# A change to a kernel

A Trainium2 kernel in Tile for eight cores. Each change is traced through the code before it is run; then its result is given, and at the end why.

## The inputs

From the reference program:

~~~python
D_MODEL = 1024
BATCH = 1
SEQ = 1024
DEPTH = 1
GRID_W = 64
CTX_LEN = 256
D_HYENA = D_MODEL // 2
SHORT_CONV = 3
FILTER_BANDS = 16
FILTER_EMB = 1 + 2 * FILTER_BANDS
FILTER_ORDER = 64
DECAY_TARGET = 1e-2
FAST_DECAY_PCT = 0.3
SLOW_DECAY_PCT = 1.5
HEAD_DIM = 64
D_ATTN = D_MODEL // 2
N_HEADS = D_ATTN // HEAD_DIM
N_KV_HEADS = N_HEADS // 4
GQA_GROUP = N_HEADS // N_KV_HEADS
D_KV = N_KV_HEADS * HEAD_DIM
WINDOW = 128
BLOCK = 128
NB_SIDE = WINDOW // BLOCK
KEYS_PER_BLOCK = (2 * NB_SIDE + 1) * BLOCK
ROPE_BASE = 10000.0
NEG_INF = -1e30
N_BRANCHES = 2
IN_SPLITS = (3 * D_HYENA, 3 * D_HYENA + D_ATTN, 3 * D_HYENA + D_ATTN + D_KV, 3 * D_HYENA + D_ATTN + 2 * D_KV)
IN_COLS = IN_SPLITS[-1] + N_BRANCHES * D_MODEL
N_GROUPS = 4
EXPERTS_PER_GROUP = 4
N_EXPERTS = N_GROUPS * EXPERTS_PER_GROUP
TOP_K = 2
D_EXPERT = D_MODEL // 4
LN_EPS = 1e-5
DEEPNORM_ALPHA = (2.0 * DEPTH) ** 0.25
DEEPNORM_BETA = (8.0 * DEPTH) ** -0.25
~~~

The reference program's inputs, by name, type and shape, before any split over the cores:

~~~text
x: bfloat16 [1, 1024, 1024]
c: bfloat16 [1, 1024]
ctx: bfloat16 [1, 256, 1024]
c_ctx: bfloat16 [1024]
ada_w: bfloat16 [1, 1024, 6144]
ada_b: bfloat16 [1, 6144]
w_in: bfloat16 [1, 1024, 4352]
hy_conv_w: bfloat16 [1, 3, 1, 1536]
hy_conv_b: bfloat16 [1, 1536]
hy_w1: bfloat16 [1, 33, 64]
hy_b1: bfloat16 [1, 64]
hy_w2: bfloat16 [1, 64, 64]
hy_b2: bfloat16 [1, 64]
hy_w3: bfloat16 [1, 64, 64]
hy_b3: bfloat16 [1, 64]
hy_w4: bfloat16 [1, 64, 1024]
hy_freq: bfloat16 [1, 64]
hy_bias: bfloat16 [1, 512]
attn_sinks: bfloat16 [1, 8]
w_branch_hy: bfloat16 [1, 512, 1024]
w_branch_attn: bfloat16 [1, 512, 1024]
w_out: bfloat16 [1, 1024, 1024]
ln1_g: bfloat16 [1, 1024]
ln1_b: bfloat16 [1, 1024]
w_group: bfloat16 [1, 1024, 4]
b_group: bfloat16 [1, 4]
w_router: bfloat16 [1, 1024, 16]
b_router: bfloat16 [1, 16]
w_gate_e: bfloat16 [1, 16, 1024, 256]
w_up_e: bfloat16 [1, 16, 1024, 256]
w_down_e: bfloat16 [1, 16, 256, 1024]
ln2_g: bfloat16 [1, 1024]
ln2_b: bfloat16 [1, 1024]
~~~

## The kernel

This version passes the check below. Parts that the changes do not touch are left out, as marked.

~~~python
import math
import ml_dtypes
import numpy as np
import concourse.bass as bass
from concourse import mybir
F32 = mybir.dt.float32
BF = mybir.dt.bfloat16
ACT = mybir.ActivationFunctionType
ALU = mybir.AluOpType
AX = mybir.AxisListType
GROUPS = [list(range(8))]
ALPHA = 2.0 ** 0.25
EPS = 1e-5
L = 1024
NEG = -1e30
def _tables():
    bf = ml_dtypes.bfloat16
    t = {}
    i = np.arange(L, dtype=np.float64)
    ang = np.pi * np.outer(2 * i + 1, 2 * i + 1) / 4096.0
    t["ctab"] = np.cos(ang).astype(bf)
    phi = np.pi * (i + 0.5) / 2048.0
# ... lines 23 to 38 left out
    col = np.tile(np.arange(64), 16)
    ra = np.concatenate([row[:, None] * inv, col[:, None] * inv], -1)
    ra = np.tile(np.repeat(ra.T, 2, axis=0), (2, 1))
# ... lines 42 to 61 left out
    return t
def input_shard_spec():
    a = ("core_a", "core_b", "hbm")
    return {
        "x": (None, a, None),
        "ctx": (None, a, None),
        "w_gate_e": (None, a, None, None),
        "w_up_e": (None, a, None, None),
        "w_down_e": (None, a, None, None),
    }
def kernel(tc, ins, outs):
# ... lines 73 to 75 left out
    V, S, G, PE, SY = nc.vector, nc.scalar, nc.gpsimd, nc.tensor, nc.sync
    def gather(out, in_, stream, pattern="R p f -> S p R f", **kw):
        with tc.collective(replica_groups=GROUPS, shared_outs=[out], sems=1, stream=stream) as cc:
            inc = cc.remote_dma_broadcast_einops(out, in_, remote_sem=cc.sems[0], **(kw or {"repeat": pattern}))
            cc.wait_inc(cc.sems[0], inc, acquire=[out])
    with tc.sbuf_pool(name="cpool", bufs=1) as cp, tc.sbuf_pool(name="work", bufs=2) as wp, \
            tc.psum_pool(name="ps", bufs=4) as pp, tc.tile_pool(name="dr", bufs=1, space=bass.MemoryType.DRAM) as dp:
        def sb(shape, dt=BF, name=None, tag=None):
            return cp.tile(shape, dt, name=name, tag=tag or name)
        def bank(dt=F32):
            return pp.tile([128, 512 if dt == F32 else 1024], dt, name="bank", tag="bank")
        adaw = ins["ada_w"][0].rearrange("(p k) n -> p k n", k=8)
        xs = sb([128, 1024], BF, "xs")
        S.dma_start(out=xs[:], in_=ins["x"][0])
        cs = sb([32, 1024], BF, "cs", "s2")
        S.dma_start(out=cs[:], in_=ins["ctx"][0])
        cin = sb([128, 8, 2], BF, "cin")
        SY.dma_start(out=cin[:, :, 0], in_=ins["c"][0].rearrange("(p k) -> p k", k=8))
        SY.dma_start(out=cin[:, :, 1], in_=ins["c_ctx"][:].rearrange("(p k) -> p k", k=8))
        adaA = sb([128, 8, 256], BF, "adaA", "q4")
        SY.dma_start(out=adaA[:], in_=adaw[:, :, bass.ds(pid * 256, 256)])
        adab = sb([1, 768], BF, "adab")
        SY.dma_start(out=adab[:, 0:256], in_=ins["ada_b"][:, bass.ds(pid * 256, 256)])
        cst = sb([128, 5, 128], BF, "cst")
        S.dma_start(out=cst[:], in_=tab["cst"][:])
        ident = cst[:, 0, :]
# ... lines 102 to 105 left out
        SY.dma_start(out=w1b[:], in_=ins["hy_w1"][0])
        zt = sb([97, 512], F32, "zt", "s3")
        SY.dma_start(out=zt[:], in_=tab["zt"][:])
# ... lines 109 to 112 left out
        SY.dma_start(out=w4[0:64], in_=ins["hy_w4"][0].rearrange("k (j c) -> k j c", j=2)[:, :, bass.ds(pid * 64, 64)])
# ... lines 114 to 121 left out
        for dst, off in cols[0:2]:
            SY.dma_start(out=dst, in_=win[:, :, bass.ds(off, 64)])
        def warm(n):
            pw = bank()
            for _ in range(n):
                PE.matmul(pw[:], ident, cst[:, 1:5, :].rearrange("p a b -> p (a b)"), start=True, stop=True)
# ... lines 128 to 142 left out
        def stats(srcs, n=128):
            st = wp.tile([128, 2, 6], F32, name="bnst", tag="bnst")
            for j in range(2):
                V.bn_stats(out=st[0:n, j, :], in_=srcs[j])
            mv = wp.tile([128, 2], F32, name="bnmv", tag="bnmv")
            V.bn_aggr(out=mv[0:n], in_=st[0:n])
            rs = wp.tile([128, 1], F32, name="bnrs", tag="bnrs")
            V.tensor_scalar(out=rs[0:n], in0=mv[0:n, 1:2], scalar1=EPS, scalar2=None, op0=ALU.add)
            G.tensor_tensor(out=rs[0:n], in0=rs[0:n], in1=mhalf[0:n], op=ALU.pow)
            return mv, rs
        def halves(t, n=128):
            return [t[0:n, 0:512], t[0:n, 512:1024]]
        with tc.manual_schedule(engines={mybir.EngineType.PE, mybir.EngineType.DVE, mybir.EngineType.Activation, mybir.EngineType.SP}):
# ... lines 156 to 184 left out
            wG = sb([128, 8, 2, 128], BF, "wG")
# ... lines 186 to 234 left out
            def layer(l, src):
                ps = bank()
                PE.matmul(ps[:], w1f[:] if l == 0 else w2f[:, l - 1, :], src[:], start=True, stop=True)
                a = wp.tile([128, 512], F32, name="fa", tag="w2a")
                V.tensor_scalar(out=a[:], in0=ps[:], scalar1=frq[:], scalar2=fbb[:, l:l + 1], op0=ALU.mult, op1=ALU.add)
                rr = wp.tile([128, 512], F32, name="fr", tag="w2b")
                V.tensor_scalar(out=rr[:], in0=a[:], scalar1=12582912.0, scalar2=12582912.0, op0=ALU.add, op1=ALU.subtract)
                V.tensor_tensor(out=a[:], in0=a[:], in1=rr[:], op=ALU.subtract)
                hdn = wp.tile([128, 512], F32 if l < 2 else BF, name="hdn", tag="hdn")
                S.activation(hdn[:], a[:], ACT.Sin, scale=2 * math.pi)
                return hdn
# ... lines 246 to 253 left out
            evk = [evs[k // 4][:].rearrange("p r (k t) -> p r k t", k=4)[:, :, k % 4, :] for k in range(8)]
            def modulated(k):
                o, i_, s1, s2 = hT[:, k, :].rearrange("p (r t) -> p r t", r=8), evk[k][:, :, 0:128], mod[:, 8 + k, 0:1], mod[:, k, 0:1]
                if k % 4 == 3:
                    S.activation(o, i_, ACT.Identity, bias=s2, scale=s1)
                else:
                    V.tensor_scalar(out=o, in0=i_, scalar1=s1, scalar2=s2, op0=ALU.mult, op1=ALU.add)
# ... lines 261 to 265 left out
            for k in range(8):
                G.tensor_scalar(out=hcT[:, k, :].rearrange("p (r t) -> p r t", r=8), in0=evk[k][:, :, 128:160],
                                scalar1=mod[:, 8 + k, 1:2], scalar2=mod[:, k, 1:2], op0=ALU.mult, op1=ALU.add)
            def proj(w):
                ps = [bank(), bank()]
                for k in range(8):
                    for n in range(2):
                        PE.matmul(ps[n][:], w[:, k, :], hT[:, k, 512 * n:512 * n + 512], start=(k == 0), stop=(k == 7))
                return ps
            def conv(dst, up, c, n):
                t = wp.tile([128, 1024], BF, name="cv", tag="w2b")
                V.tensor_scalar(out=t[0:n], in0=up[0:n, 1:1025], scalar1=c[0:n, 1:2], scalar2=c[0:n, 3:4], op0=ALU.mult, op1=ALU.add)
                V.scalar_tensor_tensor(out=t[0:n], in0=up[0:n, 0:1024], scalar=c[0:n, 0:1], in1=t[0:n], op0=ALU.mult, op1=ALU.add)
                V.scalar_tensor_tensor(out=dst, in0=up[0:n, 2:1026], scalar=c[0:n, 2:3], in1=t[0:n], op0=ALU.mult, op1=ALU.add)
# ... lines 280 to 348 left out
            def rope_(n):
                s_ = slice(512 * n, 512 * n + 512)
                psw = bank()
                PE.matmul(psw[:], cst[:, 1, :], qk[:, s_], start=True, stop=True)
                ta = wp.tile([128, 512], BF, name="ta", tag="xa", bufs=1)
                tb = wp.tile([128, 512], BF, name="tb", tag="xb", bufs=1)
                V.tensor_tensor(out=ta[:], in0=qk[:, s_], in1=rope[:, 0, s_], op=ALU.mult)
                V.tensor_tensor(out=tb[:], in0=psw[:], in1=rope[:, 1, s_], op=ALU.mult)
                V.tensor_tensor(out=rot[:, s_], in0=ta[:], in1=tb[:], op=ALU.add)
                V.tensor_copy(kk[:, s_], rot[64:128, s_])
            tho = sb([128, 8, 256], BF, "tho", "m8a")
            open_ = {}
            def gates(t, u):
                if u == 0:
                    open_[t] = bank()
                pg = open_[t]
                for k in range(8):
                    PE.matmul(pg[:, 256 * u:256 * u + 256], hT[:, k, 128 * (t + u):128 * (t + u) + 128],
                              wG[:, k].rearrange("p j c -> p (j c)"), start=(k == 0), stop=(k == 7))
                if u == 1:
                    S.activation(tho[:, t:t + 2, :], pg[:].rearrange("p (u c) -> p u c", u=2), ACT.Tanh, scale=0.5)
# ... lines 370 to 401 left out
            modd = dp.tile([1, 4096], F32, name="modd")
# ... lines 403 to 411 left out
            def dft(h):
                fp = pp.tile([128, 4, 4, 64], F32, name="fp", tag="sp", bufs=2)
                for kc in range(4):
                    for t in range(8):
                        PE.matmul(fp[:, kc].rearrange("p a c -> p (a c)"), ctab[h][:, t, 128 * kc:128 * kc + 128],
                                  R4[:, t].rearrange("p a c -> p (a c)"), start=(t == 0), stop=(t == 7))
                return fp
            def spectrum(h, fp):
# ... lines 420 to 423 left out
                Hr = wp.tile(sh3, BF, name="Hr", tag="Hr")
                Hi = wp.tile(sh3, BF, name="Hi", tag="Hi")
                t1, t2, t3, t4 = (wp.tile(sh3, F32, name=f"t{i}", tag=f"t{i}", bufs=1) for i in range(4))
# ... lines 427 to 435 left out
                m = [wp.tile(sh3, BF, name=f"m{i}", tag=f"m{i}") for i in range(4)]
# ... lines 437 to 441 left out
                V.tensor_tensor(out=Yz[:, 4 * h:4 * h + 4], in0=m[2][:], in1=m[3][:], op=ALU.subtract)
            def inverse():
                py = [bank(), bank()]
                for kc in range(8):
                    for j, yy in enumerate((Yr, Yz)):
                        for n in range(2):
                            mv_ = ctab[n][:, kc, :] if j == 0 else ctab[1 - n][:, kc, ::-1]
                            PE.matmul(py[n][64 * n:64 * n + 64, :], yy[:, kc, :], mv_, start=(j == 0 and kc == 0), stop=(j == 1 and kc == 7))
                V.tensor_tensor(out=Yc[64:128, 0:4, :], in0=py[0][0:64, :].rearrange("p (a b) -> p a b", b=128),
                                in1=x0l[:].rearrange("p (a b) -> p a b", b=128), op=ALU.mult)
                V.tensor_tensor(out=Yc[64:128, 4:8, :], in0=py[1][64:128, :].rearrange("p (a b) -> p a b", b=128),
                                in1=vx0[64:128, 512:1024].rearrange("p (a b) -> p a b", b=128), op=ALU.mult)
            st = {}
            def blocks(n):
                return [n] + ([n - 1] if n > 0 else []) + ([n + 1] if n < 7 else [])
            def smm(n):
                q = rot[0:64, 128 * n:128 * n + 128]
                sp = pp.tile([128, 1024], F32, name="sp", tag="sp", bufs=2)
                PE.matmul(sp[:, 0:256], q, kc_[:], start=True, stop=True)
                for i, bl in enumerate(blocks(n)):
                    o = 256 + 128 * i
                    PE.matmul(sp[:, o:o + 128], q, kk[:, 128 * bl:128 * bl + 128], start=True, stop=(bl == n))
                    if bl != n:
                        PE.matmul(sp[:, o:o + 128], ident, cst[:, 2 if bl < n else 3, :], start=False, stop=True)
                st["s", n] = sp
            def smx(n):
                sp = st.pop(("s", n))
                nk = 256 + 128 * len(blocks(n))
                mx = wp.tile([128, 1], F32, name="mx", tag="mx")
                V.reduce_max(out=mx[:], in_=sp[:, 0:nk], axis=AX.X)
                nm = wp.tile([128, 1], F32, name="nm", tag="nm")
                V.tensor_scalar(out=nm[:], in0=mx[:], scalar1=-0.125, scalar2=nsink[:], op0=ALU.mult, op1=ALU.min)
                P = wp.tile([128, 640], BF, name="P", tag="P")
                sm = wp.tile([128, 2], F32, name="sm", tag="sm")
                S.activation(P[:, 0:nk], sp[:, 0:nk], ACT.Exp, bias=nm[:], scale=0.125, accum_out=sm[:, 0:1])
                S.activation(sm[:, 1:2], nm[:], ACT.Exp, bias=psink[:])
                st[n] = (P, sm, nk)
            def flip(n):
                P, sm, nk = st[n]
                den = wp.tile([128, 1], F32, name="den", tag="den")
                V.tensor_tensor(out=den[:], in0=sm[:, 0:1], in1=sm[:, 1:2], op=ALU.add)
                V.reciprocal(out=den[:], in_=den[:])
                Pn = wp.tile([128, 640], BF, name="Pn", tag="Pn")
                V.tensor_scalar(out=Pn[:, 0:nk], in0=P[:, 0:nk], scalar1=den[:], scalar2=None, op0=ALU.mult)
                ptp = bank(BF)
                for i in range(nk // 128):
                    PE.transpose(ptp[:, 128 * i:128 * i + 128], Pn[:, 128 * i:128 * i + 128], ident)
                PT = wp.tile([128, 640], BF, name="PT", tag="PT")
                S.copy(PT[:, 0:nk], ptp[:, 0:nk])
                st[n] = PT
            def values(n):
                PT = st.pop(n)
                if n % 4 == 0:
                    st["po"] = bank()
                po = st["po"]
                vals = [vc[:, 0, :], vc[:, 1, :]] + [va[:, bl, :] for bl in blocks(n)]
                for i, vv in enumerate(vals):
                    PE.matmul(po[0:64, 128 * (n % 4):128 * (n % 4) + 128], vv, PT[:, 128 * i:128 * i + 128], start=(i == 0), stop=(i == len(vals) - 1))
                if n % 4 == 3:
                    S.copy(Yc[0:64, n - 3:n + 1, :], po[0:64, :].rearrange("p (a b) -> p a b", b=128))
            f0 = dft(0)
            spectrum(0, f0)
# ... lines 504 to 513 left out
            inverse()
            wbo = sb([128, 2, 8, 1024], BF, "wbo_", "wbo")
            wb, wo = wbo[:, 0], wbo[:, 1]
            SY.dma_start(out=wb[64:128], in_=ins["w_branch_hy"][0].rearrange("(r c) n -> c r n", c=64))
            SY.dma_start(out=wb[0:64], in_=ins["w_branch_attn"][0].rearrange("(r c) n -> c r n", c=64))
            SY.dma_start(out=wo, in_=ins["w_out"][0].rearrange("(k p) n -> p k n", p=128))
            bcs = [sb([128, 2, 1024], F32, f"bc{h}", f"tc{h}") for h in range(2)]
            for h in range(2):
                SY.dma_start(out=bcs[h][:].rearrange("p a n -> p (a n)"), in_=modd[:, 2048 * h:2048 * h + 2048].to_broadcast([128, 2048]))
            g1b, sh2b, sc2b, g2b = bcs[0][:, 0, :], bcs[0][:, 1, :], bcs[1][:, 0, :], bcs[1][:, 1, :]
            g8 = sb([16, 128], BF, "g8")
            SY.dma_start(out=g8[0:8], in_=ins["ln1_g"][0].rearrange("(k p) -> k p", p=128))
            SY.dma_start(out=g8[8:16], in_=ins["ln1_b"][0].rearrange("(k p) -> k p", p=128))
            s8_ = sb([16, 128], F32, "s8_")
            SY.dma_start(out=s8_[:], in_=modd[0, 1024:3072].rearrange("(k p) -> k p", p=128))
            mg = sb([128, 1024], BF, "mg", "s11")
            mgT = sb([128, 8, 128], BF, "mgT", "s12")
            r4 = lambda ap: ap.rearrange("p (a b) -> p a b", b=128)
            we = sb([128, 2, 2, 8, 256], BF, "we", "ht")
            weg, weu = we[:, 0], we[:, 1]
            for e in range(2):
                SY.dma_start(out=weg[:, e], in_=ins["w_gate_e"][0, e].rearrange("(k p) f -> p k f", p=128))
                SY.dma_start(out=weu[:, e], in_=ins["w_up_e"][0, e].rearrange("(k p) f -> p k f", p=128))
            lnp = sb([128, 4, 1024], BF, "lnp", "m8a")
            for j, n in enumerate(["ln1_g", "ln1_b", "ln2_g", "ln2_b"]):
                SY.dma_start(out=lnp[:, j, :], in_=ins[n][:].to_broadcast([128, 1024]))
            g1h = sb([128, 1024], BF, "g1h", "s9")
            g2h = sb([128, 1024], BF, "g2h", "s8")
            fill = {0: (4, 1), 1: (6, 0), 2: (6, 1)}
            for n in range(8):
                if n < 6:
                    smm(n + 2)
                flip(n)
                if n < 6:
                    smx(n + 2)
                if n == 3:
                    S.activation(g1h[:], g1b, ACT.Copy, scale=0.5)
                    V.tensor_scalar(out=sc2b, in0=sc2b, scalar1=1.0, scalar2=None, op0=ALU.add)
                if n == 7:
                    S.copy(g2h[:], g2b)
                if n > 3:
                    V.tensor_tensor(out=wo[:, n - 4, :], in0=wo[:, n - 4, :], in1=g1h[:], op=ALU.mult)
                if n in fill:
                    gates(*fill[n])
                if n > 0:
                    values(n - 1)
            values(7)
        th = sb([128, 8, 2, 128], BF, "th", "big0")
        gather(th[:].rearrange("p r j c -> p r (j c)"), tho[:], "y", rearrange="R p S f -> S p R f")
        Ya = sb([128, 8, 128], BF, "Ya", "s13")
        gather(Ya[:], Yc[:], "x", rearrange="R p S f -> S p R f")
        with tc.manual_schedule(engines={mybir.EngineType.PE, mybir.EngineType.DVE}):
            lh = sb([128, 8, 3], F32, "lh")
            V.memset(lh[:, :, 2], 1.0)
            pgt = bank(BF)
            PE.transpose(pgt[:, 0:16], g8[:], cst[0:16, 0, 0:16])
            V.tensor_copy(lh[:, :, 0:2], pgt[:, 0:16].rearrange("p (a k) -> p k a", k=8))
            psc = bank()
            PE.transpose(psc[:, 0:16], s8_[:], idf[0:16, 0:16])
            sT = sb([128, 16], F32, "sT")
            V.tensor_copy(sT[:, 0:8], psc[:, 0:8])
            V.tensor_scalar(out=sT[:, 8:16], in0=psc[:, 8:16], scalar1=1.0, scalar2=None, op0=ALU.add)
            wm = sb([128, 8, 20], F32, "wm")
            V.tensor_tensor(out=wm[:], in0=wr[:], in1=sT[:, 8:16].unsqueeze(2).to_broadcast([128, 8, 20]), op=ALU.mult)
            wg = sb([128, 8, 20], F32, "wg")
            V.tensor_tensor(out=wg[:], in0=wm[:], in1=lh[:, :, 0:1].to_broadcast([128, 8, 20]), op=ALU.mult)
            prw = bank()
            for k in range(8):
                PE.matmul(prw[0:3, 0:20], lh[:, k, :], wm[:, k, :], start=(k == 0), stop=(k == 7))
            prs = bank()
            for k in range(8):
                PE.matmul(prs[0:1, 0:20], sT[:, k:k + 1], wr[:, k, :], start=(k == 0), stop=(k == 7))
            rows = sb([3, 20], F32, "rows")
            V.tensor_copy(rows[:], prw[0:3, 0:20])
            V.tensor_tensor(out=br[:], in0=br[:], in1=prs[0:1, 0:20], op=ALU.add)
            pco = bank()
            for j in range(3):
                PE.matmul(pco[:, 32 * j:32 * j + 20], idf[0:3, j:j + 1].to_broadcast([3, 128]), rows[:], start=True, stop=True)
            PE.matmul(pco[:, 96:116], onef[:], br[:], start=True, stop=True)
            rcc = sb([128, 4, 20], F32, "rcc")
            V.tensor_copy(rcc[:], pco[:, 0:128].rearrange("p (a b) -> p a b", b=32)[:, :, 0:20])
            for k in range(4, 8):
                V.tensor_tensor(out=wo[:, k, :], in0=wo[:, k, :], in1=g1h[:], op=ALU.mult)
            warm(6)
            br_ = []
            for n in range(2):
                s_ = slice(512 * n, 512 * n + 512)
                ph_, pa_ = bank(), bank()
                for r in range(8):
                    PE.matmul(ph_[:], Ya[64:128, r, :], wb[64:128, r, s_], start=(r == 0), stop=(r == 7))
                    PE.matmul(pa_[:], Ya[0:64, r, :], wb[0:64, r, s_], start=(r == 0), stop=(r == 7))
                br_.append((ph_, pa_))
            for n in range(2):
                s_ = slice(512 * n, 512 * n + 512)
                ph_, pa_ = br_[n]
                ma = wp.tile([128, 512], BF, name="ma", tag="xa", bufs=1)
                mb = wp.tile([128, 512], BF, name="mb", tag="xb", bufs=1)
                V.scalar_tensor_tensor(out=r4(ma[:]), in0=th[:, 4 * n:4 * n + 4, 0, :], scalar=1.0, in1=r4(ph_[:]), op0=ALU.add, op1=ALU.mult)
                V.scalar_tensor_tensor(out=r4(mb[:]), in0=th[:, 4 * n:4 * n + 4, 1, :], scalar=1.0, in1=r4(pa_[:]), op0=ALU.add, op1=ALU.mult)
                V.tensor_tensor(out=mg[:, s_], in0=ma[:], in1=mb[:], op=ALU.add)
            for n in range(2):
                for f in range(2):
                    V.tensor_tensor(out=wed[:, n, f, :], in0=wed[:, n, f, :], in1=g2h[:], op=ALU.mult)
            x1 = sb([128, 1024], F32, "x1", "x1")
            pxo = pp.tile([128, 2, 512], F32, name="pxo", tag="sp", bufs=2)
            for m in range(2):
                for j in range(2):
                    PE.matmul(pxo[:, m, :], cst2[:, 2 + j, :], xs[:, 512 * m:512 * m + 512], start=(j == 0), stop=False)
            for n in range(2):
                pmg = bank(BF)
                for k in range(4):
                    PE.transpose(pmg[:, 128 * k:128 * k + 128], mg[:, 512 * n + 128 * k:512 * n + 128 * k + 128], ident)
                S.copy(mgT[:, 4 * n:4 * n + 4, :], pmg[:, 0:512].rearrange("p (a b) -> p a b", b=128))
                if n == 0:
                    for k in range(4):
                        for m in range(2):
                            PE.matmul(pxo[:, m, :], mgT[:, k, :], wo[:, k, 512 * m:512 * m + 512], start=False, stop=False)
            for m in range(2):
                for k in range(4, 8):
                    PE.matmul(pxo[:, m, :], mgT[:, k, :], wo[:, k, 512 * m:512 * m + 512], start=False, stop=(k == 7))
        xp = sb([128, 1024], F32, "xp", "wG")
        x1T = sb([128, 8, 128], F32, "x1T", "q4")
        for n in range(2):
            S.copy(xp[:, 512 * n:512 * n + 512], pxo[:, n, :])
            pt2 = bank()
            for k in range(4):
                kk_ = 4 * n + k
                PE.transpose(pt2[:, 128 * k:128 * k + 128], xp[:, 128 * kk_:128 * kk_ + 128], idf[:])
            S.copy(x1T[:, 4 * n:4 * n + 4, :], pt2[:].rearrange("p (a b) -> p a b", b=128))
        pr = bank()
        for k in range(8):
            PE.matmul(pr[:, 0:20], x1T[:, k, :], wg[:, k, :], start=(k == 0), stop=(k == 7))
        done = []
        def norm_affine(dst, src_, mul, add):
            mv, rs = stats([src_[:, 0:512], src_[:, 512:1024]])
            done.extend([mv, rs])
            for n in range(2):
                s_ = slice(512 * n, 512 * n + 512)
                V.scalar_tensor_tensor(out=dst[:, s_], in0=src_[:, s_], scalar=mv[:, 0:1], in1=mul[:, s_], op0=ALU.subtract, op1=ALU.mult)
            for n in range(2):
                s_ = slice(512 * n, 512 * n + 512)
                V.scalar_tensor_tensor(out=dst[:, s_], in0=dst[:, s_], scalar=rs[:], in1=add[:, s_], op0=ALU.mult, op1=ALU.add)
        norm_affine(x1, pxo[:].rearrange("p a b -> p (a b)"), lnp[:, 0, :], lnp[:, 1, :])
        mv0, rs0 = done
        lt0 = sb([128, 20], F32, "lt0")
        V.scalar_tensor_tensor(out=lt0[:], in0=rcc[:, 0, :], scalar=mv0[:, 0:1], in1=pr[:, 0:20], op0=ALU.mult, op1=ALU.subtract)
        lt1 = sb([128, 20], F32, "lt1")
        V.scalar_tensor_tensor(out=lt1[:], in0=lt0[:], scalar=rs0[:], in1=rcc[:, 1, :], op0=ALU.mult, op1=ALU.subtract)
        mv, rs = stats(halves(x1))
        lt = sb([128, 20], F32, "lt")
        V.scalar_tensor_tensor(out=lt[:], in0=rcc[:, 2, :], scalar=mv[:, 0:1], in1=lt1[:], op0=ALU.mult, op1=ALU.add)
        nrs = sb([128, 1], F32, "nrs")
        V.tensor_scalar(out=nrs[:], in0=rs[:], scalar1=-1.0, scalar2=None, op0=ALU.mult)
        lg = sb([128, 20], F32, "lg")
        V.scalar_tensor_tensor(out=lg[:], in0=lt[:], scalar=nrs[:], in1=rcc[:, 3, :], op0=ALU.mult, op1=ALU.add)
        gm = sb([128, 1], F32, "gm")
        V.reduce_max(out=gm[:], in_=lg[:, 0:4], axis=AX.X)
        ohb = sb([128, 4], BF, "ohb")
        V.tensor_scalar(out=ohb[:], in0=lg[:, 0:4], scalar1=gm[:], scalar2=None, op0=ALU.is_ge)
        pps = bank()
        PE.matmul(pps[:, 0:4], cst2[:, 1, :], ohb[:], start=True, stop=True)
        PE.matmul(pps[0:1, 8:12], onesb[:, 0:1], ohb[:], start=True, stop=True)
        pmk = sb([128, 4], BF, "pmk")
        V.tensor_tensor(out=pmk[:], in0=pps[:, 0:4], in1=ohb[:], op=ALU.mult)
        perm = []
        for rd in range(2):
            pe_ = sb([128, 4, 64], BF, f"perm{rd}")
            V.tensor_tensor(out=pe_[:], in0=cst2[:, 0, 64 * rd:64 * rd + 64].unsqueeze(1).to_broadcast([128, 4, 64]),
                            in1=pmk[:].unsqueeze(2).to_broadcast([128, 4, 64]), op=ALU.is_equal)
            perm.append(pe_)
        h2 = sb([128, 1024], F32, "h2", "wG")
        h2b = sb([128, 1024], BF, "h2b", "s8")
        for n in range(2):
            s_ = slice(512 * n, 512 * n + 512)
            V.scalar_tensor_tensor(out=h2[:, s_], in0=x1[:, s_], scalar=mv[:, 0:1], in1=sc2b[:, s_], op0=ALU.subtract, op1=ALU.mult)
        for n in range(2):
            s_ = slice(512 * n, 512 * n + 512)
            V.scalar_tensor_tensor(out=h2b[:, s_], in0=h2[:, s_], scalar=rs[:], in1=sh2b[:, s_], op0=ALU.mult, op1=ALU.add)
        mo = sb([128, 7, 2048], BF, "mo", "wbo")
        rcv = [sb([128, 2, 8, 256], BF, f"rcv{rd}", f"big{rd}") for rd in range(2)]
        def spread(rd, h):
            sp = pp.tile([128, 4, 4, 64], F32, name="spm", tag="sp", bufs=2)
            for k in range(4):
                PE.matmul(sp[:, k].rearrange("p g w -> p (g w)"), h2b[:, 128 * (4 * h + k):128 * (4 * h + k) + 128],
                          perm[rd][:].rearrange("p g w -> p (g w)"), start=True, stop=True)
            snd = mo[:, 2 * rd + h, :].rearrange("p (g d k w) -> p g d k w", g=4, d=2, k=4)
            S.copy(snd[:, :, 0], sp[:].rearrange("p k g w -> p g k w"))
        def double(rd, h):
            snd = mo[:, 2 * rd + h, :].rearrange("p (g d f) -> p g d f", g=4, d=2)
            V.tensor_copy(snd[:, :, 1], snd[:, :, 0])
            gather(rcv[rd][:, h], mo[:, 2 * rd + h, :].rearrange("p (s f) -> p s f", s=8), "xy"[h], rearrange="R p S f -> S p R f")
        gsnd = [mo[:, 4, 1024 * rd:1024 * rd + 1024].rearrange("p (s f) -> p s f", s=8) for rd in range(2)]
        grc = sb([128, 2, 8, 128], BF, "grc", "q4")
        def send_gates(rd):
            pg_ = sb([128, 4, 4, 64], BF, f"pgt{rd}", f"s{4 + rd}")
            V.tensor_tensor(out=pg_[:], in0=perm[rd][:].unsqueeze(2).to_broadcast([128, 4, 4, 64]),
                                                in1=gat[:].rearrange("p (g e) -> p g e", e=4).unsqueeze(3).to_broadcast([128, 4, 4, 64]), op=ALU.mult)
            for b in range(2):
                pgb = bank()
                PE.matmul(pgb[:], onesb[:], pg_[:, 2 * b:2 * b + 2].rearrange("p g e w -> p (g e w)"), start=True, stop=True)
                S.copy(gsnd[rd][:, 4 * b:4 * b + 4, :], pgb[:].rearrange("p (s f) -> p s f", s=4))
            gather(grc[:, rd], gsnd[rd], "a", rearrange="R p S f -> S p R f")
        with tc.manual_schedule(engines={mybir.EngineType.DVE, mybir.EngineType.PE}):
            oh = sb([128, 4], F32, "oh")
            V.tensor_scalar(out=oh[:], in0=ohb[:], scalar1=-NEG, scalar2=-NEG, op0=ALU.mult, op1=ALU.subtract)
            ml = sb([128, 16], F32, "ml")
            V.tensor_tensor(out=ml[:].rearrange("p (g e) -> p g e", e=4), in0=lg[:, 4:20].rearrange("p (g e) -> p g e", e=4),
                            in1=oh[:].unsqueeze(2).to_broadcast([128, 4, 4]), op=ALU.add)
            m8 = sb([128, 8], F32, "m8")
            V.max(out=m8[:], in_=ml[:])
            ng = sb([128, 2], F32, "ng")
            V.tensor_scalar(out=ng[:, 0:1], in0=gm[:], scalar1=-1.0, scalar2=None, op0=ALU.mult)
            V.tensor_scalar(out=ng[:, 1:2], in0=m8[:, 0:1], scalar1=-1.0, scalar2=None, op0=ALU.mult)
            eg = sb([128, 4], F32, "eg")
            dn = sb([128, 2], F32, "dn")
            S.activation(eg[:], lg[:, 0:4], ACT.Exp, bias=ng[:, 0:1], accum_out=dn[:, 0:1])
            ee = sb([128, 16], F32, "ee")
            S.activation(ee[:], ml[:], ACT.Exp, bias=ng[:, 1:2])
            spread(0, 0)
            spread(0, 1)
            double(0, 0)
            sel = sb([128, 16], F32, "sel")
            V.scalar_tensor_tensor(out=sel[:], in0=ml[:], scalar=m8[:, 1:2], in1=ee[:], op0=ALU.is_ge, op1=ALU.mult)
            V.reduce_sum(out=dn[:, 1:2], in_=sel[:], axis=AX.X)
            dd = sb([128, 1], F32, "dd")
            V.tensor_tensor(out=dd[:], in0=dn[:, 0:1], in1=dn[:, 1:2], op=ALU.mult)
            V.reciprocal(out=dd[:], in_=dd[:])
            gat = sb([128, 16], BF, "gat")
            V.tensor_scalar(out=gat[:], in0=sel[:], scalar1=dd[:], scalar2=None, op0=ALU.mult)
            double(0, 1)
            warm(3)
            send_gates(0)
            warm(7)
        cnt = sb([1, 4], F32, "cnt")
        V.tensor_copy(cnt[:], pps[0:1, 8:12])
        call = sb([1, 8, 4], F32, "call")
        gather(call[:], cnt[:], "a")
        cmx = sb([1, 1], F32, "cmx")
        V.reduce_max(out=cmx[:], in_=call[:].rearrange("p a b -> p (a b)"), axis=AX.X)
        cmi = sb([1, 1], mybir.dt.int32, "cmi")
        V.tensor_copy(cmi[:], cmx[:])
        hid = [[[sb([128, 512], BF, f"hid{rd}{e}{f}", f"s{[[0, 1, 2, 3], [6, 7, 9, 10]][rd][2 * e + f]}") for f in range(2)] for e in range(2)] for rd in range(2)]
        def up(rd):
            for e in range(2):
                ps = [[bank(), bank()] for f in range(2)]
                for f in range(2):
                    for h in range(2):
                        for j, w in enumerate((weg, weu)):
                            for k in range(4):
                                PE.matmul(ps[f][j][:], w[:, e, 4 * h + k, 128 * f:128 * f + 128],
                                          rcv[rd][:, h, :, 64 * k:64 * k + 64], start=(h == 0 and k == 0), stop=(h == 1 and k == 3))
                for f in range(2):
                    sg = wp.tile([128, 512], BF, name="sg", tag="sg")
                    S.activation(sg[:], ps[f][0][:], ACT.Silu)
                    sgg = wp.tile([128, 512], BF, name="sgg", tag="P")
                    V.tensor_tensor(out=sgg[:].rearrange("p (r w) -> p r w", w=64), in0=sg[:].rearrange("p (r w) -> p r w", w=64),
                                    in1=grc[:, rd, :, 64 * e:64 * e + 64], op=ALU.mult)
                    V.tensor_tensor(out=hid[rd][e][f][:], in0=sgg[:], in1=ps[f][1][:], op=ALU.mult)
        def down(rd, ysnd, c):
            for r2 in range(4):
                pd = bank()
                for u in range(2):
                    R = 2 * r2 + u
                    for i in range(4):
                        for n in range(2):
                            PE.matmul(pd[64 * n:64 * n + 64, 256 * u:256 * u + 256], hid[rd][i // 2][i % 2][:, 64 * R:64 * R + 64],
                                      wed[:, i // 2, i % 2, 512 * n + 256 * c:512 * n + 256 * c + 256], start=(i == 0), stop=(i == 3))
                (S.copy if r2 % 2 == 0 else V.tensor_copy)(ysnd[:, 2 * r2:2 * r2 + 2, :], pd[:].rearrange("p (u f) -> p u f", u=2))
        ys1 = [mo[:, 5 + c, :].rearrange("p (s f) -> p s f", s=8) for c in range(2)]
        for c in range(2):
            G.memset(ys1[c], 0.0)
        yrc1 = sb([128, 2, 8, 256], BF, "yrc1", "tc0")
        up(0)
        for h in range(2):
            spread(1, h)
            double(1, h)
        send_gates(1)
        PT = []
        for rd in range(2):
            ptp = bank(BF)
            for g in range(4):
                for n in range(2):
                    PE.transpose(ptp[64 * n:64 * n + 64, 128 * g:128 * g + 128], perm[rd][:, g, :], ident)
            pt_ = sb([128, 4, 128], BF, f"PTr{rd}")
            S.copy(pt_[:], ptp[:, 0:512].rearrange("p (g t) -> p g t", g=4))
            PT.append(pt_)
        full = nc.values_load(cmi[0:1, 0:1], min_val=0, max_val=128)
        with tc.If(full > 64):
            up(1)
            for c in range(2):
                down(1, ys1[c], c)
        for c in range(2):
            gather(yrc1[:, c], ys1[c], "xy"[c], rearrange="R p S f -> S p R f")
        py = [pp.tile([128, 2, 512], F32, name="pyo", tag="sp", bufs=2) for c in range(2)]
        def combine(rd, yrc, c):
            for R in range(8):
                for n in range(2):
                    PE.matmul(py[c][:, n, 0:256], PT[rd][64 * n:64 * n + 64, R // 2, :], yrc[64 * n:64 * n + 64, c, R, :],
                              start=(rd == 1 and R == 0), stop=(rd == 0 and R == 7))
        ys0 = sb([128, 2, 8, 256], BF, "ys0", "ht")
        yrc0 = sb([128, 2, 8, 256], BF, "yrc0", "big0")
        x2 = sb([128, 2, 2, 256], F32, "x2", "wG")
        st2 = sb([128, 2, 6], F32, "st2")
        cv = lambda ap, c: ap.rearrange("p (n c f) -> p n c f", n=2, c=2)[:, :, c, :]
        for c in range(2):
            down(0, ys0[:, c], c)
            gather(yrc0[:, c], ys0[:, c], "xy"[c], rearrange="R p S f -> S p R f")
        for c in range(2):
            combine(1, yrc1, c)
        for c in range(2):
            combine(0, yrc0, c)
            V.scalar_tensor_tensor(out=x2[:, c], in0=cv(x1[:], c), scalar=ALPHA, in1=py[c][:, :, 0:256], op0=ALU.mult, op1=ALU.add)
            V.bn_stats(out=st2[:, c, :], in_=x2[:, c].rearrange("p n f -> p (n f)"))
        mv2 = sb([128, 2], F32, "mv2")
        V.bn_aggr(out=mv2[:], in_=st2[:])
        rs2 = sb([128, 1], F32, "rs2")
        V.tensor_scalar(out=rs2[:], in0=mv2[:, 1:2], scalar1=EPS, scalar2=None, op0=ALU.add)
        G.tensor_tensor(out=rs2[:], in0=rs2[:], in1=mhalf[:], op=ALU.pow)
        ob = sb([128, 2, 2, 256], BF, "ob", "s8")
        for c in range(2):
            V.scalar_tensor_tensor(out=x2[:, c], in0=x2[:, c], scalar=mv2[:, 0:1], in1=cv(lnp[:, 2, :], c), op0=ALU.subtract, op1=ALU.mult)
        for c in range(2):
            V.scalar_tensor_tensor(out=ob[:, c], in0=x2[:, c], scalar=rs2[:], in1=cv(lnp[:, 3, :], c), op0=ALU.mult, op1=ALU.add)
        for c in range(2):
            oa = sb([128, 8, 512], BF, f"oa{c}", f"big{c}")
            gather(oa[:], ob[:, c].rearrange("p n f -> p (n f)"), "xy"[c])
            for n in range(2):
                (SY if n == 0 else S).dma_start(out=outs[0][0].rearrange("(r p) f -> p r f", p=128)[:, :, 512 * n + 256 * c:512 * n + 256 * c + 256],
                                                in_=oa[:, :, 256 * n:256 * n + 256])
~~~

## The check

Each version is built for the chip and then run in the instruction-level simulator with its race detector on. The run must end, and the outputs must be finite and agree with the reference within bounds. A version can fail by a data race, a semaphore race, a deadlock, NaN or inf, wrong values, a read of memory that it has not written, or a refusal by the build. The simulator fills memory that was never written with NaN and refuses most reads of bytes that still belong to an earlier tile. Tile gives a tile its slot at its first write; tiles of one tag take their slots in the order in which the code first writes them, while other ready work may be reordered; a deadlock over slots is found when the kernel is built.

## Change 1, to the kernel above

~~~diff
--- before.py
+++ after.py
@@ -517,10 +517,9 @@
             SY.dma_start(out=wb[64:128], in_=ins["w_branch_hy"][0].rearrange("(r c) n -> c r n", c=64))
             SY.dma_start(out=wb[0:64], in_=ins["w_branch_attn"][0].rearrange("(r c) n -> c r n", c=64))
             SY.dma_start(out=wo, in_=ins["w_out"][0].rearrange("(k p) n -> p k n", p=128))
-            bcs = [sb([128, 2, 1024], F32, f"bc{h}", f"tc{h}") for h in range(2)]
-            for h in range(2):
-                SY.dma_start(out=bcs[h][:].rearrange("p a n -> p (a n)"), in_=modd[:, 2048 * h:2048 * h + 2048].to_broadcast([128, 2048]))
-            g1b, sh2b, sc2b, g2b = bcs[0][:, 0, :], bcs[0][:, 1, :], bcs[1][:, 0, :], bcs[1][:, 1, :]
+            g1b, g2b = (sb([128, 1024], F32, f"bc{h}", f"tc{h}") for h in range(2))
+            for t, o in ((g1b, 0), (g2b, 3072)):
+                SY.dma_start(out=t[:], in_=modd[:, o:o + 1024].to_broadcast([128, 1024]))
             g8 = sb([16, 128], BF, "g8")
             SY.dma_start(out=g8[0:8], in_=ins["ln1_g"][0].rearrange("(k p) -> k p", p=128))
             SY.dma_start(out=g8[8:16], in_=ins["ln1_b"][0].rearrange("(k p) -> k p", p=128))
@@ -547,10 +546,9 @@
                 if n < 6:
                     smx(n + 2)
                 if n == 3:
-                    S.activation(g1h[:], g1b, ACT.Copy, scale=0.5)
-                    V.tensor_scalar(out=sc2b, in0=sc2b, scalar1=1.0, scalar2=None, op0=ALU.add)
+                    S.activation(g1h[:], g1b[:], ACT.Copy, scale=0.5)
                 if n == 7:
-                    S.copy(g2h[:], g2b)
+                    S.copy(g2h[:], g2b[:])
                 if n > 3:
                     V.tensor_tensor(out=wo[:, n - 4, :], in0=wo[:, n - 4, :], in1=g1h[:], op=ALU.mult)
                 if n in fill:
@@ -562,7 +560,7 @@
         gather(th[:].rearrange("p r j c -> p r (j c)"), tho[:], "y", rearrange="R p S f -> S p R f")
         Ya = sb([128, 8, 128], BF, "Ya", "s13")
         gather(Ya[:], Yc[:], "x", rearrange="R p S f -> S p R f")
-        with tc.manual_schedule(engines={mybir.EngineType.PE, mybir.EngineType.DVE}):
+        with tc.manual_schedule(engines={mybir.EngineType.PE, mybir.EngineType.DVE, mybir.EngineType.Activation}):
             lh = sb([128, 8, 3], F32, "lh")
             V.memset(lh[:, :, 2], 1.0)
             pgt = bank(BF)
@@ -592,9 +590,25 @@
             PE.matmul(pco[:, 96:116], onef[:], br[:], start=True, stop=True)
             rcc = sb([128, 4, 20], F32, "rcc")
             V.tensor_copy(rcc[:], pco[:, 0:128].rearrange("p (a b) -> p a b", b=32)[:, :, 0:20])
+            shb = sb([128, 8], BF, "shb")
+            V.tensor_copy(shb[:], sT[:, 0:8])
+            pbe = bank()
+            for j in range(2):
+                for e in range(2):
+                    for f in range(2):
+                        q = 4 * j + 2 * e + f
+                        for k in range(8):
+                            PE.matmul(pbe[:, q:q + 1], we[:, j, e, k, 128 * f:128 * f + 128], shb[:, k:k + 1], start=(k == 0), stop=(k == 7))
+            ebias = sb([128, 2, 2, 2], F32, "ebias")
+            V.tensor_copy(ebias[:], pbe[:, 0:8].rearrange("p (j e f) -> p j e f", j=2, e=2))
             for k in range(4, 8):
                 V.tensor_tensor(out=wo[:, k, :], in0=wo[:, k, :], in1=g1h[:], op=ALU.mult)
-            warm(6)
+            for k in range(8):
+                if k < 5:
+                    S.activation(we[:, :, :, k, :], we[:, :, :, k, :], ACT.Copy, scale=sT[:, 8 + k:9 + k])
+                else:
+                    V.tensor_scalar(out=we[:, :, :, k, :], in0=we[:, :, :, k, :], scalar1=sT[:, 8 + k:9 + k], scalar2=None, op0=ALU.mult)
+            warm(3)
             br_ = []
             for n in range(2):
                 s_ = slice(512 * n, 512 * n + 512)
@@ -664,6 +678,11 @@
         V.scalar_tensor_tensor(out=lt[:], in0=rcc[:, 2, :], scalar=mv[:, 0:1], in1=lt1[:], op0=ALU.mult, op1=ALU.add)
         nrs = sb([128, 1], F32, "nrs")
         V.tensor_scalar(out=nrs[:], in0=rs[:], scalar1=-1.0, scalar2=None, op0=ALU.mult)
+        nmr = sb([128, 1], F32, "nmr")
+        V.tensor_tensor(out=nmr[:], in0=mv[:, 0:1], in1=nrs[:], op=ALU.mult)
+        h2b = sb([128, 1024], BF, "h2b", "s8")
+        for n in range(2):
+            S.activation(h2b[:, 512 * n:512 * n + 512], x1[:, 512 * n:512 * n + 512], ACT.Identity, bias=nmr[:], scale=rs[:])
         lg = sb([128, 20], F32, "lg")
         V.scalar_tensor_tensor(out=lg[:], in0=lt[:], scalar=nrs[:], in1=rcc[:, 3, :], op0=ALU.mult, op1=ALU.add)
         gm = sb([128, 1], F32, "gm")
@@ -681,14 +700,6 @@
             V.tensor_tensor(out=pe_[:], in0=cst2[:, 0, 64 * rd:64 * rd + 64].unsqueeze(1).to_broadcast([128, 4, 64]),
                             in1=pmk[:].unsqueeze(2).to_broadcast([128, 4, 64]), op=ALU.is_equal)
             perm.append(pe_)
-        h2 = sb([128, 1024], F32, "h2", "wG")
-        h2b = sb([128, 1024], BF, "h2b", "s8")
-        for n in range(2):
-            s_ = slice(512 * n, 512 * n + 512)
-            V.scalar_tensor_tensor(out=h2[:, s_], in0=x1[:, s_], scalar=mv[:, 0:1], in1=sc2b[:, s_], op0=ALU.subtract, op1=ALU.mult)
-        for n in range(2):
-            s_ = slice(512 * n, 512 * n + 512)
-            V.scalar_tensor_tensor(out=h2b[:, s_], in0=h2[:, s_], scalar=rs[:], in1=sh2b[:, s_], op0=ALU.mult, op1=ALU.add)
         mo = sb([128, 7, 2048], BF, "mo", "wbo")
         rcv = [sb([128, 2, 8, 256], BF, f"rcv{rd}", f"big{rd}") for rd in range(2)]
         def spread(rd, h):
@@ -703,7 +714,7 @@
             V.tensor_copy(snd[:, :, 1], snd[:, :, 0])
             gather(rcv[rd][:, h], mo[:, 2 * rd + h, :].rearrange("p (s f) -> p s f", s=8), "xy"[h], rearrange="R p S f -> S p R f")
         gsnd = [mo[:, 4, 1024 * rd:1024 * rd + 1024].rearrange("p (s f) -> p s f", s=8) for rd in range(2)]
-        grc = sb([128, 2, 8, 128], BF, "grc", "q4")
+        grc = [sb([128, 8, 128], BF, f"grc{rd}", ("s13", "s12")[rd]) for rd in range(2)]
         def send_gates(rd):
             pg_ = sb([128, 4, 4, 64], BF, f"pgt{rd}", f"s{4 + rd}")
             V.tensor_tensor(out=pg_[:], in0=perm[rd][:].unsqueeze(2).to_broadcast([128, 4, 4, 64]),
@@ -712,7 +723,7 @@
                 pgb = bank()
                 PE.matmul(pgb[:], onesb[:], pg_[:, 2 * b:2 * b + 2].rearrange("p g e w -> p (g e w)"), start=True, stop=True)
                 S.copy(gsnd[rd][:, 4 * b:4 * b + 4, :], pgb[:].rearrange("p (s f) -> p s f", s=4))
-            gather(grc[:, rd], gsnd[rd], "a", rearrange="R p S f -> S p R f")
+            gather(grc[rd][:], gsnd[rd], "a", rearrange="R p S f -> S p R f")
         with tc.manual_schedule(engines={mybir.EngineType.DVE, mybir.EngineType.PE}):
             oh = sb([128, 4], F32, "oh")
             V.tensor_scalar(out=oh[:], in0=ohb[:], scalar1=-NEG, scalar2=-NEG, op0=ALU.mult, op1=ALU.subtract)
@@ -741,9 +752,18 @@
             gat = sb([128, 16], BF, "gat")
             V.tensor_scalar(out=gat[:], in0=sel[:], scalar1=dd[:], scalar2=None, op0=ALU.mult)
             double(0, 1)
-            warm(3)
             send_gates(0)
-            warm(7)
+            PT = {}
+            def transposed(rd):
+                ptp = bank(BF)
+                for g in range(4):
+                    for n in range(2):
+                        PE.transpose(ptp[64 * n:64 * n + 64, 128 * g:128 * g + 128], perm[rd][:, g, :], ident)
+                pt_ = sb([128, 4, 128], BF, f"PTr{rd}")
+                S.copy(pt_[:], ptp[:, 0:512].rearrange("p (g t) -> p g t", g=4))
+                PT[rd] = pt_
+            transposed(0)
+            warm(8)
         cnt = sb([1, 4], F32, "cnt")
         V.tensor_copy(cnt[:], pps[0:1, 8:12])
         call = sb([1, 8, 4], F32, "call")
@@ -764,11 +784,11 @@
                                           rcv[rd][:, h, :, 64 * k:64 * k + 64], start=(h == 0 and k == 0), stop=(h == 1 and k == 3))
                 for f in range(2):
                     sg = wp.tile([128, 512], BF, name="sg", tag="sg")
-                    S.activation(sg[:], ps[f][0][:], ACT.Silu)
+                    S.activation(sg[:], ps[f][0][:], ACT.Silu, bias=ebias[:, 0, e, f:f + 1])
                     sgg = wp.tile([128, 512], BF, name="sgg", tag="P")
                     V.tensor_tensor(out=sgg[:].rearrange("p (r w) -> p r w", w=64), in0=sg[:].rearrange("p (r w) -> p r w", w=64),
-                                    in1=grc[:, rd, :, 64 * e:64 * e + 64], op=ALU.mult)
-                    V.tensor_tensor(out=hid[rd][e][f][:], in0=sgg[:], in1=ps[f][1][:], op=ALU.mult)
+                                    in1=grc[rd][:, :, 64 * e:64 * e + 64], op=ALU.mult)
+                    V.scalar_tensor_tensor(out=hid[rd][e][f][:], in0=ps[f][1][:], scalar=ebias[:, 1, e, f:f + 1], in1=sgg[:], op0=ALU.add, op1=ALU.mult)
         def down(rd, ysnd, c):
             for r2 in range(4):
                 pd = bank()
@@ -779,61 +799,55 @@
                             PE.matmul(pd[64 * n:64 * n + 64, 256 * u:256 * u + 256], hid[rd][i // 2][i % 2][:, 64 * R:64 * R + 64],
                                       wed[:, i // 2, i % 2, 512 * n + 256 * c:512 * n + 256 * c + 256], start=(i == 0), stop=(i == 3))
                 (S.copy if r2 % 2 == 0 else V.tensor_copy)(ysnd[:, 2 * r2:2 * r2 + 2, :], pd[:].rearrange("p (u f) -> p u f", u=2))
-        ys1 = [mo[:, 5 + c, :].rearrange("p (s f) -> p s f", s=8) for c in range(2)]
-        for c in range(2):
-            G.memset(ys1[c], 0.0)
-        yrc1 = sb([128, 2, 8, 256], BF, "yrc1", "tc0")
         up(0)
-        for h in range(2):
-            spread(1, h)
-            double(1, h)
-        send_gates(1)
-        PT = []
-        for rd in range(2):
-            ptp = bank(BF)
-            for g in range(4):
-                for n in range(2):
-                    PE.transpose(ptp[64 * n:64 * n + 64, 128 * g:128 * g + 128], perm[rd][:, g, :], ident)
-            pt_ = sb([128, 4, 128], BF, f"PTr{rd}")
-            S.copy(pt_[:], ptp[:, 0:512].rearrange("p (g t) -> p g t", g=4))
-            PT.append(pt_)
-        full = nc.values_load(cmi[0:1, 0:1], min_val=0, max_val=128)
-        with tc.If(full > 64):
-            up(1)
-            for c in range(2):
-                down(1, ys1[c], c)
-        for c in range(2):
-            gather(yrc1[:, c], ys1[c], "xy"[c], rearrange="R p S f -> S p R f")
-        py = [pp.tile([128, 2, 512], F32, name="pyo", tag="sp", bufs=2) for c in range(2)]
-        def combine(rd, yrc, c):
-            for R in range(8):
-                for n in range(2):
-                    PE.matmul(py[c][:, n, 0:256], PT[rd][64 * n:64 * n + 64, R // 2, :], yrc[64 * n:64 * n + 64, c, R, :],
-                              start=(rd == 1 and R == 0), stop=(rd == 0 and R == 7))
         ys0 = sb([128, 2, 8, 256], BF, "ys0", "ht")
         yrc0 = sb([128, 2, 8, 256], BF, "yrc0", "big0")
         x2 = sb([128, 2, 2, 256], F32, "x2", "wG")
         st2 = sb([128, 2, 6], F32, "st2")
         cv = lambda ap, c: ap.rearrange("p (n c f) -> p n c f", n=2, c=2)[:, :, c, :]
+        def combine(rd, yrc, c):
+            py = pp.tile([128, 2, 512], F32, name="pyo", tag="sp", bufs=2)
+            for R in range(8):
+                for n in range(2):
+                    PE.matmul(py[:, n, 0:256], PT[rd][64 * n:64 * n + 64, R // 2, :], yrc[64 * n:64 * n + 64, c, R, :],
+                              start=(R == 0), stop=(R == 7))
+            return py
         for c in range(2):
             down(0, ys0[:, c], c)
             gather(yrc0[:, c], ys0[:, c], "xy"[c], rearrange="R p S f -> S p R f")
+        full = nc.values_load(cmi[0:1, 0:1], min_val=0, max_val=128)
+        with tc.If(full > 64):
+            for h in range(2):
+                spread(1, h)
+                double(1, h)
+            send_gates(1)
+            transposed(1)
+            up(1)
+            yrc1 = sb([128, 2, 8, 256], BF, "yrc1", "tc0")
+            for c in range(2):
+                ys1 = mo[:, 5 + c, :].rearrange("p (s f) -> p s f", s=8)
+                down(1, ys1, c)
+                gather(yrc1[:, c], ys1, "xy"[c], rearrange="R p S f -> S p R f")
+            for c in range(2):
+                py = combine(1, yrc1, c)
+                V.scalar_tensor_tensor(out=cv(x1[:], c), in0=py[:, :, 0:256], scalar=1.0 / ALPHA, in1=cv(x1[:], c), op0=ALU.mult, op1=ALU.add)
         for c in range(2):
-            combine(1, yrc1, c)
-        for c in range(2):
-            combine(0, yrc0, c)
-            V.scalar_tensor_tensor(out=x2[:, c], in0=cv(x1[:], c), scalar=ALPHA, in1=py[c][:, :, 0:256], op0=ALU.mult, op1=ALU.add)
+            py = combine(0, yrc0, c)
+            V.scalar_tensor_tensor(out=x2[:, c], in0=cv(x1[:], c), scalar=ALPHA, in1=py[:, :, 0:256], op0=ALU.mult, op1=ALU.add)
             V.bn_stats(out=st2[:, c, :], in_=x2[:, c].rearrange("p n f -> p (n f)"))
         mv2 = sb([128, 2], F32, "mv2")
         V.bn_aggr(out=mv2[:], in_=st2[:])
         rs2 = sb([128, 1], F32, "rs2")
         V.tensor_scalar(out=rs2[:], in0=mv2[:, 1:2], scalar1=EPS, scalar2=None, op0=ALU.add)
         G.tensor_tensor(out=rs2[:], in0=rs2[:], in1=mhalf[:], op=ALU.pow)
+        nm2 = sb([128, 1], F32, "nm2")
+        V.tensor_scalar(out=nm2[:], in0=mv2[:, 0:1], scalar1=rs2[:], scalar2=-1.0, op0=ALU.mult, op1=ALU.mult)
         ob = sb([128, 2, 2, 256], BF, "ob", "s8")
+        xn2 = sb([128, 2, 2, 256], BF, "xn2", "s9")
         for c in range(2):
-            V.scalar_tensor_tensor(out=x2[:, c], in0=x2[:, c], scalar=mv2[:, 0:1], in1=cv(lnp[:, 2, :], c), op0=ALU.subtract, op1=ALU.mult)
-        for c in range(2):
-            V.scalar_tensor_tensor(out=ob[:, c], in0=x2[:, c], scalar=rs2[:], in1=cv(lnp[:, 3, :], c), op0=ALU.mult, op1=ALU.add)
+            S.activation(xn2[:, c], x2[:, c], ACT.Identity, bias=nm2[:], scale=rs2[:])
+            V.tensor_tensor(out=xn2[:, c], in0=xn2[:, c], in1=cv(lnp[:, 2, :], c), op=ALU.mult)
+            V.tensor_tensor(out=ob[:, c], in0=xn2[:, c], in1=cv(lnp[:, 3, :], c), op=ALU.add)
         for c in range(2):
             oa = sb([128, 8, 512], BF, f"oa{c}", f"big{c}")
             gather(oa[:], ob[:, c].rearrange("p n f -> p (n f)"), "xy"[c])
~~~

### Trace

1. The hunks in order.
- `bcs` becomes two [128,1024] F32 tiles, `g1b` (tag `tc0`) and `g2b` (`tc1`), loaded from `modd` offsets 0 and 3072. The broadcast loads of sh2 and sc2 go.
- The loop over n: the `sc2b` add goes, and `g1b[:]`, `g2b[:]` are used.
- The second manual schedule also takes Activation.
- New `shb`, a bank `pbe`, `ebias`, and an in-place scaling of `we` (tag `ht`). `warm(6)` becomes `warm(3)`.
- `h2b` (tag `s8`) is now written by two Identity activations, with new `nmr`. `h2` (tag `wG`) goes.
- `grc` splits into two tiles, tags `s13` and `s12`.
- `transposed(0)` moves into the third manual schedule.
- `up` takes its biases from `ebias`.
- The tail: the memsets of `ys1` go, `down(0)` moves before the `If`, and the rest of round 1 moves into it (spread, gates, transposes, gathers, `combine(1)`), where `up(1)` and `down(1)` already stood. Tags: `ht`, `big0`, `tc0`, `bank`, `sp`.
- The final norm uses `nm2` and `xn2` (tag `s9`).

2. Modulation rows. `s8_` loads `modd[0, 1024:3072]` as 16 rows of 128, so `sT[:, 0:8]` is sh2 and `sT[:, 8:16]` is 1 + sc2. `modd` holds g1, sh2, sc2, g2 at 0, 1024, 2048, 3072 by the old views, so 3072 for `g2b` is right. No printed line still reads `sh2b` or `sc2b` after the removals.

3. The bias. Does folding keep the value? Old input: x̂·(1+sc)+sh with x̂ = (x1−mean)·rs. The new `h2b` is `rs*x1 + nmr`, with nmr = mean·(−rs), which is x̂. Weights scaled by row k give W(1+sc), and `ebias` = Wᵀsh must use unscaled weights. The matmuls on `we` precede the scaling in code and Tile orders the write after those reads. For j=0,e=0,f=0, q=0; for j=1,e=0,f=1, q=5; the last is q=7, and the copy reads columns 0:8 as (j e f). Empty slots now get silu(bias), but their gates are zero in `grc`. The values agree.

4. PSUM of `pbe`. Eight groups share a bank, each with its own `start` at k=0. Does clearing one group's bits spoil another? The Trainium skill's PSUM page says a first matmul clears bits of the bank, not data, and that the harm falls on groups still open. Here group q ends at k=7 before q+1 starts, and matmuls complete in order, so finished columns keep their data.

5. Operands. `we[:, :, :, k, :]` is [128,2,2,256] bf16, with a [128,1] F32 pointer scale on either engine. For k=0..4 ScalarE takes it, for 5..7 VectorE. `ebias[:, 1, e, f:f + 1]` is a [128,1] pointer scalar beside one PSUM tensor and one SBUF tensor, so there is one PSUM tensor input only. `nmr` and `rs` are F32 [128,1]. These are legal.

6. Small tags. `grc[0]` is 8·128·2 = 2048 bytes, equal to `Ya` (`s13`); `grc[1]` equals `mgT` (`s12`). Both old tiles have their last reads in the second manual schedule, earlier in code. `h2b` on `s8` follows `g2h`, whose reads are the `wed` products. `ob` on `s8` follows the last `spread(1, h)`. `xn2` on `s9` follows `hid[1][1][0]`, which is used only within the `If`. `x2` on `wG` follows `xp`.

7. Round 1 in the `If`. `ys1` lost its memset; is it written before its gather? `down(1)` copies `2*r2:2*r2 + 2` for r2 = 0..3, covering all eight s. If the branch is skipped, nothing outside reads `yrc1`. The sum: x1 + py/ALPHA, later times ALPHA, restores the term. All cores take the same branch, as `cmx` is a maximum over the gathered counts. Collectives within a branch: the Trainium skill does not say, so this stays open without counting as a fault.

8. The moved `down(0)`. Who holds the slot of `ys0`? `ys0 = sb([128, 2, 8, 256], BF, "ys0", "ht")` is in `cpool` with `bufs=1`, and `we = sb([128, 2, 2, 8, 256], BF, "we", "ht")` has the same tag: one slot. The first write of `ys0` is the `S.copy` at r2=0 in `down(0, ys0[:, 0], 0)`. It needs `we` released, and a release depends on all accessors of the tile.

The accessors of `we` now include `up(1)`, which reads `weg` and `weu` as `w[:, e, 4 * h + k, ...]` inside the `If`. Formerly `up(1)` stood before the first write of `ys0`; now it stands after both `down(0)` calls. So the copies of `down(0)` cannot go until the `If` has run.

9. Can `If` simply run first, since other ready work may be reordered? `up(1)` needs banks. The `bank` tag has 4 slots, first written in code order. After `up(0)`, the tiles are: `pd` for c=0, r2=0..3 (four slots), then `pd` for c=1, r2=0..3, then in the `If` those of `send_gates(1)`, `transposed(1)` and `up(1)`. Each `pd` is released only after its copy into `ysnd`, alternating `S.copy` and `V.tensor_copy`, all into `ys0`. With no slot for `ys0` no copy runs: four `pd` fill all four banks, the fifth (c=1, r2=0) cannot be written, and the banks of the `If` come behind it in the order of the tag.

10. The cycle then: `ys0` waits for `we`, `we` waits for `up(1)`, `up(1)` waits for a bank behind the `pd` tiles, and `pd` waits for the copy into `ys0`. Does the runtime condition open it? No: the tiles and accessors are traced whether or not the branch is taken at run time. Does another line shift `ys0` elsewhere? Its tag is printed as `ht`, and `we` is neither copied nor reloaded. The cycle stands on every schedule.

11. Remaining places. `yrc0` on `big0` follows `rcv[0]`, last read by `up(0)`, so no such conflict. `yrc1` on `tc0` follows `g1b`, read at n=3. `sp` has two slots; `py` in `combine` is released by its reader each trip. `PT` is a dict, filled at 0 before and at 1 inside the branch before `combine(1)`. The final norm: `nm2` = −mean·rs, then times and plus `lnp` rows 2 and 3, as before.

12. Weighing. The arithmetic and the small tags close. The one certain fault is the slot cycle over `ht` and `bank`, met while slots are allocated in the build, before any value is computed. Were the slot handed over regardless, `up(1)` would read overwritten weights, but the release rule makes the wait come first. The forecast is a deadlock found by the build.

Verdict before the run: it deadlocks (chance of passing: 4 in 100).

### Result

The version deadlocked.

~~~text
concourse.bass_interp.DeadlockException: Deadlock detected!
Tile ys0_1601 (needed by I-1622, InstTensorCopy from kernel.py::801) is waiting for a slot of tag 'ht' of pool 'cpool' (bufs=1); all of that tag's slots are held by we_831.
Tile bank_1681 (needed by I-1682, InstMatmult from kernel.py::799) is waiting for a slot of tag 'bank' (without tag= or offset=, a tile's tag is its name) of pool 'ps' (bufs=4); all of that tag's slots are held by bank_1605, bank_1623, bank_1641, bank_1659.
If the tiles on a line above must be live at the same time, raise bufs= for their tag or give some of them another tag.
Core 0, ins I-1679, InstRemoteDMABroadcastHostgenTriggerAnt from kernel.py::79 deadlocked waiting for instruction I-1658, InstTensorCopy from kernel.py::801 to complete in instruction I-1679
Core 0, ins I-1679, InstRemoteDMABroadcastHostgenTriggerAnt from kernel.py::79 deadlocked waiting for instruction I-1640, InstTensorCopy from kernel.py::801 to complete in instruction I-1679
Core 0, ins I-1680, InstRemoteWaitInc from kernel.py::80 deadlocked waiting for instruction I-1679, InstRemoteDMABroadcastHostgenTriggerAnt from kernel.py::79 to complete in instruction I-1680
Core 0, ins I-1683, InstMatmult from kernel.py::799 deadlocked waiting for instruction I-1682, InstMatmult from kernel.py::799 to start in instruction I-1683
Core 0, ins I-1684, InstMatmult from kernel.py::799 deadlocked waiting for instruction I-1682, InstMatmult from kernel.py::799 to start in instruction I-1684
Core 0, ins
~~~

## Trying a fix

Steps 8 to 10 found this: `ys0_1601` waits on `ht`, held by `we_831`; `bank_1681`, fifth `pd`, waits behind `bank_1605`, `bank_1623`, `bank_1641`, `bank_1659`. The moved `down(0)` sets it off. `ys0` needs a slot free before the `If`; `tc1`, last holder `g2b`, has no later printed tenant.

~~~diff
--- before.py
+++ after.py
@@ -801,5 +801,5 @@
                 (S.copy if r2 % 2 == 0 else V.tensor_copy)(ysnd[:, 2 * r2:2 * r2 + 2, :], pd[:].rearrange("p (u f) -> p u f", u=2))
         up(0)
-        ys0 = sb([128, 2, 8, 256], BF, "ys0", "ht")
+        ys0 = sb([128, 2, 8, 256], BF, "ys0", "tc1")
         yrc0 = sb([128, 2, 8, 256], BF, "yrc0", "big0")
         x2 = sb([128, 2, 2, 256], F32, "x2", "wG")
~~~

`g2b` is last read by the copy at n == 7, so `ys0` gets its slot, each `pd` drains and `up(1)` finds banks. `ys0` takes 8192 bytes per partition against 4096 for `g2b`, but the old `bcs[1]` held 8192 in `tc1`, so the space should fit. The main risk is a fault hidden behind the deadlock: the gathers inside the `If` and the semaphores they share with those outside. Passing is more likely than not. Chance of passing: 72 in 100.

The patched version passed the check.

The run confirms that with `ys0` on `tc1` the slot cycle is gone, and that the rest of the change passes as well; the patched version was not run on a chip. The patch cures the fault and keeps the whole change. It gives up at most 4096 bytes per partition that the smaller `g2b` could have saved in `tc1`; it gives up none if a left-out line already puts a tile of 8192 bytes on that tag. Whether the run took the branch is not shown. No other printed line needs the same mend.

## Why change 1 failed

A tile takes its slot at its first write and needs the earlier tile of that slot released, and a release depends on all accessors, those inside an `If` included. The first half comes from the check's description; the message shows the wait. In the passing kernel `up(1)` stood before both `down(0)` calls, so all reads of `we` preceded the first write of `ys0`. In the change the wait for `we` becomes a cycle through the banks: four `pd` tiles hold all of them until their copies into `ys0` run, and the banks of `up(1)` come behind the fifth `pd`. Building stops during ordering, so no program exists and nothing reaches a chip.

The trace in hindsight. Steps 8 to 10 decided it, and they hold. The pass of the patched version supports, for the simulator, what steps 3, 4 and 6 argued: the folded bias, the eight groups in `pbe` and the small tags used outside the branch. It also shows that the gathers inside the `If`, left open in step 7, are accepted by the build. Whether the test's counts take the branch is not shown, so the values of round 1 in its new place rest on step 7's argument.

To carry over. When a consumer comes to stand behind other work, as `up(1)` in the `If` behind both `down(0)` calls, list every tag whose old tile it still reads, and look for a tile that needs that slot and is first written before the consumer. Such a tile must wait for the consumer, and it deadlocks if the consumer in turn needs something held behind that wait, here a bank.
